# A change to a kernel

A Trainium2 kernel in raw Bass. Each change is traced through the code before it is run; then its result is given, and at the end why.

## The inputs

From the reference program:

~~~python
D_MODEL = 1024
BATCH = 1
SEQ = 1024
DEPTH = 1
CHUNK = 64
Q_BLOCK = 128
D_PLE = 256
D_MIX = D_MODEL
RET_WIDTH = D_MIX // 2
RET_HEADS = 4
RET_HEAD_DIM = RET_WIDTH // RET_HEADS
MLA_HEADS = 4
MLA_NOPE_DIM = 128
MLA_ROPE_DIM = 64
MLA_V_DIM = (D_MIX - RET_WIDTH) // MLA_HEADS
MLA_QK_DIM = MLA_NOPE_DIM + MLA_ROPE_DIM
Q_LORA = 256
KV_LORA = 128
D_FF = -(-8 * D_MODEL // (3 * 256)) * 256
ROPE_BASE = 10000.0
RMS_EPS = 1e-6
GN_EPS = 1e-5
IN_SIZES = (RET_WIDTH, RET_WIDTH, RET_WIDTH, RET_WIDTH, Q_LORA, KV_LORA, MLA_ROPE_DIM)
IN_COLS = sum(IN_SIZES)
IN_SPLITS = tuple(int(v) for v in np.cumsum(IN_SIZES)[:-1])
kernel_name = "hybrid_retention_mla_block"
_drawn_inputs = setup_inputs
def setup_inputs(seed: int = 0) -> dict:
    key = jax.random.key(seed)
    ks = jax.random.split(key, 20)
    f32 = jnp.float32
    def w(k, shape, fan_in):
        return jax.random.normal(k, shape, f32) * (fan_in ** -0.5)
    def gain(k, shape):
        return 1.0 + 0.02 * jax.random.normal(k, shape, f32)
    start = jax.random.randint(ks[2], (BATCH, 1), 0, 4096, dtype=jnp.int32)
    positions = (start + jnp.arange(SEQ, dtype=jnp.int32)[None, :]).astype(jnp.int32)
    return {
        "x": jax.random.normal(ks[0], (BATCH, SEQ, D_MODEL), f32),
        "p": jax.random.normal(ks[1], (DEPTH, BATCH, SEQ, D_PLE), f32),
        "positions": positions,
        "mix_norm_g": gain(ks[3], (DEPTH, D_MODEL)),
        "w_in": w(ks[4], (DEPTH, D_MODEL, IN_COLS), D_MODEL),
        "q_norm_g": gain(ks[5], (DEPTH, Q_LORA)),
        "w_uq": w(ks[6], (DEPTH, Q_LORA, MLA_HEADS * MLA_QK_DIM), Q_LORA),
        "kv_norm_g": gain(ks[7], (DEPTH, KV_LORA)),
        "w_ukv": w(ks[8], (DEPTH, KV_LORA, MLA_HEADS * (MLA_NOPE_DIM + MLA_V_DIM)), KV_LORA),
        "w_o": w(ks[9], (DEPTH, D_MIX, D_MODEL), D_MIX),
        "ffn_norm_g": gain(ks[10], (DEPTH, D_MODEL)),
        "w_ffn_gate": w(ks[11], (DEPTH, D_MODEL, D_FF), D_MODEL),
        "w_ffn_up": w(ks[12], (DEPTH, D_MODEL, D_FF), D_MODEL),
        "w_ffn_down": w(ks[13], (DEPTH, D_FF, D_MODEL), D_FF),
        "ple_norm_g": gain(ks[14], (DEPTH, D_MODEL)),
        "w_ple_gate": w(ks[15], (DEPTH, D_MODEL, D_MODEL), D_MODEL),
        "w_ple_proj": w(ks[16], (DEPTH, D_PLE, D_MODEL), D_PLE),
        "final_norm_g": gain(ks[17], (D_MODEL,)),
    }
def setup_inputs(seed=0):
    import zlib
    import numpy as np
    out = dict(_drawn_inputs(seed))
    spreads = {}
    factors = {'mix_norm_g': 3.549,
     'q_norm_g': 8.0,
     'kv_norm_g': 8.0,
     'ffn_norm_g': 4.538,
     'ple_norm_g': 8.0,
     'final_norm_g': 2.872}
    for name, (base, spread) in spreads.items():
        noise = np.random.default_rng([zlib.crc32(name.encode()), seed]).standard_normal(out[name].shape)
        drawn = base * np.exp(spread * noise) if base else spread * noise
        out[name] = __import__('jax').numpy.asarray(drawn.astype(out[name].dtype))
    for name, factor in factors.items():
        out[name] = (out[name] * factor).astype(out[name].dtype)
    return out
~~~

## The kernel

This version passes the check below. Parts that the changes do not touch are left out, as marked.

~~~python
from contextlib import ExitStack
import numpy as np
import concourse.bass as bass
from concourse import mybir
F32 = mybir.dt.float32
F32R = mybir.dt.float32r
I32 = mybir.dt.int32
U16 = mybir.dt.uint16
ALU = mybir.AluOpType
ACT = mybir.ActivationFunctionType
AXX = mybir.AxisListType.X
P = 128
S = 1024
D = 1024
T = S // P
K = D // P
CHUNK = 64
HEADS = 4
HD = 128
ROPE = 64
QL, KVL = 256, 128
MLA_IN = QL + KVL + ROPE
QK = HD + ROPE
FF = 2816
GROUP = 2
NG = FF // P // GROUP
PLE = 256
HALF = 512
EPS, GN_EPS = 1e-6, 1e-5
SCALE = float(QK) ** -0.5
MASKED = -3.0e38
TWO_PI = 2.0 * np.pi
PI_A = 6.28125
PI_B = float(np.float32(np.floor((TWO_PI - PI_A) * 2.0 ** 18) / 2.0 ** 18))
PI_C = float(TWO_PI - PI_A - PI_B)
ROUND = 1.5 * 2.0 ** 23
C_IDENT, C_INV, C_DEC = 0, P, P + 64
C_KDEC = C_DEC + HEADS * P
C_CDEC = C_KDEC + HEADS
C_END = C_CDEC + HEADS
def shape_tables():
    table = np.zeros((P, C_END), np.float32)
    table[:, C_IDENT:C_IDENT + P] = np.eye(P)
    half = HD // 2
    scaled = np.float32(-np.log(10000.0)) * np.arange(half, dtype=np.float32) / np.float32(half)
    table[:, C_INV:C_INV + half] = np.exp(scaled)
    log_g = np.log1p(-np.exp2(-5.0 - np.arange(HEADS)))
    i = np.arange(P)
    query_decay = np.zeros((P, HEADS * P), np.float32)
    for h in range(HEADS):
        seen = (i[:, None] // CHUNK) <= (i[None, :] // CHUNK)
        decay = np.exp(log_g[h] * np.abs(i[:, None] - i[None, :])) * seen * HD ** -0.5
        table[:, C_DEC + h * P:C_DEC + (h + 1) * P] = decay
        table[:, C_KDEC + h] = np.exp(log_g[h] * (P - 1.0 - i)) * HD ** -0.5
        table[:, C_CDEC + h] = np.exp(log_g[h] * P)
        query_decay[:, h * P:(h + 1) * P] = np.exp(log_g[h] * (i + 1.0))[None, :]
    return table, query_decay
def build(nc, t_in, out):
    ctx = ExitStack()
    with ctx:
        def sb(name, shape, dt=F32):
            return ctx.enter_context(nc.sbuf_tensor(name, shape, dt))
        def sem(name):
            return ctx.enter_context(nc.semaphore(name))
        X = sb("X", [P, T * D])
        HTH = sb("HTH", [P, K, S], F32R)
        HTL = sb("HTL", [P, K, S], F32R)
        WF = sb("WF", [P, 20480], F32R)
        RAW = sb("RAW", [P, 4096])
        TMP = sb("TMP", [P, 4096])
        TAB = sb("TAB", [P, 2, T, 64])
        CST = sb("CST", [P, C_END])
        GB = sb("GB", [P, D])
        GC = sb("GC", [P, QL + KVL])
        POS = sb("POS", [P, T], I32)
        POSF = sb("POSF", [P, T])
        NEGH = sb("NEGH", [P, 16])
        PIH = sb("PIH", [P, 1])
# ... lines 79 to 84 stand in the diff
        COS, SIN = TAB[:, 0], TAB[:, 1]
        JUNK = TAB[:, :, :, :].rearrange("p a t n -> p (a t n)")
        RET = X[:, 0:T * HALF].rearrange("p (t n) -> p t n", t=T)
        CKV = X[:, T * HALF:2 * T * HALF].rearrange("p (t n) -> p t n", t=T)
        VALL = CKV
        QDEC = GB[:, HALF:2 * HALF]
        def tmp(a, n):
            return TMP[:, a:a + n]
        def bank(b, n=HALF):
            return PS[:, b, 0:n]
        class Norm:
            def __init__(self, name, rows=True, turned=True, split=True):
                self.squares = sem(name + "_squares")
                self.rstd = sem(name + "_rstd")
                if rows:
                    self.normed = sem(name + "_normed")
                if turned:
                    self.turned = sem(name + "_turned")
                if split:
                    self.hi = sem(name + "_hi")
                    self.lo = sem(name + "_lo")
        n_mix, n_ple = Norm("mix", rows=False, turned=False), Norm("ple", rows=False)
        n_ffn, n_out = Norm("ffn", split=False), Norm("final", turned=False, split=False)
        s_att = sem("s_att")
        s_e = [sem(f"s_e{i}") for i in range(4)]
        s_ident, s_const, s_gain, s_gk = sem("s_ident"), sem("s_const"), sem("s_gain"), sem("s_gk")
        s_warm, w_even_hi, w_even_lo = sem("s_warm"), sem("w_even_hi"), sem("w_even_lo")
        s_x = [sem(f"s_x{i}") for i in range(4)]
        s_raw = [sem(f"s_raw{i}") for i in range(4)]
        s_rawb = [sem(f"s_rawb{i}") for i in range(4)]
        w_hi, w_lo = sem("w_hi"), sem("w_lo")
        s_setup, s_tab, s_sin = sem("s_setup"), sem("s_tab"), sem("s_sin")
        lat_done, ckv_out = sem("lat_done"), sem("ckv_out")
        lat_rstd, lat_rows, lat_rope = sem("lat_rstd"), sem("lat_rows"), sem("lat_rope")
        def big(slot, part, k, n=HALF):
            a = slot * 8192 + part * 4096 + k * HALF
            return WF[:, a:a + n]
        def raw(m):
            return RAW[:, (m % 4) * 1024:(m % 4) * 1024 + 1024]
        M_LAT, M_RET, M_WO1, M_FFN = 0, 4, 20, 24
        M_PLE = M_FFN + NG * 6
        def arrived(eng, m, more=0):
            eng.wait_ge(s_raw[m % 4], 16 * (m // 4 + 1) + more)
        def split_hi(e, m, dst, src, more=0):
            arrived(e, m, more * 4)
            nc.scalar.copy(dst, src).then_inc(w_hi, 1)
        def split_lo(e, m, dst, hi, src, more=0):
            e.wait_ge(w_hi, m + 1 + more)
            nc.vector.tensor_tensor(dst, src, hi.bitcast(F32), ALU.subtract).then_inc(w_lo, 1)
        def granule_hi(e, g, c, m):
            a = g * 8192 + c * 1024
            split_hi(e, m, WF[:, a:a + 1024], raw(m))
        def granule_lo(e, g, c, m):
            a = g * 8192 + c * 1024
            split_lo(e, m, WF[:, a + 4096:a + 5120], WF[:, a:a + 1024], raw(m))
        def gained_hi(dst, src, gain):
            return nc.scalar.activation(dst, src, ACT.Copy, scale=gain)
        def gained_lo(dst, src, hi, gain):
            return nc.vector.scalar_tensor_tensor(dst, src, gain, hi.bitcast(F32), ALU.mult, ALU.subtract)
        def mixed_hi(gains, g, c, src, n=HALF):
            for i in range(2):
                a = g * 8192 + c * 1024 + i * HALF
                last = gained_hi(WF[:, a:a + n], src[:, i * n:i * n + n], gains[:, 2 * c + i:2 * c + i + 1])
            last.then_inc(w_hi, 1)
        def mixed_lo(gains, g, c, src, n=HALF):
            for i in range(2):
                a = g * 8192 + c * 1024 + i * HALF
                last = gained_lo(WF[:, a + 4096:a + 4096 + n], src[:, i * n:i * n + n], WF[:, a:a + n],
                                 gains[:, 2 * c + i:2 * c + i + 1])
            last.then_inc(w_lo, 1)
        def product(dst, tile, slot, n=HALF, before=None):
            tok = slice(tile * P, tile * P + P)
            for k in range(K):
                if before:
                    before(k)
                w_h, w_l = big(slot, 0, k, n), big(slot, 1, k, n)
                nc.tensor.matmul(dst, HTH[:, k, tok], w_h, start=(k == 0), stop=False)
                nc.tensor.matmul(dst, HTH[:, k, tok], w_l, start=False, stop=False)
                last = nc.tensor.matmul(dst, HTL[:, k, tok], w_h, start=False, stop=(k == K - 1))
            return last
        def words_of(x):
            return x.bitcast(U16).rearrange("p (n b) -> p b n", b=2)
        def halves(x):
            return x.rearrange("p (b n) -> p b n", b=2)
        def blocks(x):
            return x.rearrange("p (c n) -> p c n", n=P)
# ... lines 171 to 209 left out
        def sp_1(e):
# ... lines 211 to 238 left out
            sp_head_weights(e, 0, 0)
            turned(5)
            sp_head_weights(e, 0, 1)
            rows(3)
            turned(6)
            sp_head_weights(e, 0, 2)
            sp_head_weights(e, 0, 3)
# ... lines 246 to 345 left out
            link(nc.vector.tensor_scalar(turns, ang, 1.0 / TWO_PI, ROUND, ALU.mult, ALU.add))
            link(nc.vector.tensor_scalar(turns, turns, ROUND, None, ALU.subtract))
            link(nc.vector.scalar_tensor_tensor(ang, turns, -PI_A, ang, ALU.mult, ALU.add))
        N_FIRST, N_TAB = 5, 9
        def tables_act(e):
            e.wait_ge(s_tab, N_TAB)
            turns = tmp(1536, 512).rearrange("p (t n) -> p t n", t=T)
            nc.scalar.activation(SIN, COS, ACT.Sin).then_inc(s_sin, 1)
            e.wait_ge(s_sin, 1)
            nc.scalar.activation(COS, turns, ACT.Sin, bias=PIH[:, 0:1], scale=-1.0).then_inc(s_sin, 1)
        def dve_1(e):
            def weights_lo(c):
                e.wait_ge(w_hi, M_RET + c + 1)
                mixed_lo(GK, 0, c, raw(c))
            def low(t, k=0, n=K):
                e.wait_ge(n_mix.hi, 2 * t + (k + n) // 4)
                d = slice(t * P, t * P + P)
                nc.vector.tensor_tensor(HTL[:, k:k + n, d], rows_turned(t)[:, k:k + n], HTH[:, k:k + n, d].bitcast(F32),
                                        ALU.subtract).then_inc(n_mix.lo, n // 4)
            def slices(c):
                for i in range(2):
                    a = 8192 + c * 1024 + i * HALF
                    e.wait_ge(w_hi if i else w_even_hi, c + 1)
                    gained_lo(WF[:, a + 4096:a + 4096 + MLA_IN], raw(c)[:, i * MLA_IN:(i + 1) * MLA_IN],
                              WF[:, a:a + MLA_IN], GK[:, 2 * c + i:2 * c + i + 1]).then_inc(w_lo if i else w_even_lo, 1)
            low(0, 0, 4)
            slices(0)
            low(0, 4, 4)
            slices(1)
            slices(2)
            slices(3)
            low(1)
            for t in range(T):
                if t + 2 < T:
                    low(t + 2)
                if t == 2:
                    e.wait_ge(s_const, 16 * 4)
                if t in (3, 4):
                    tables_dve(e, t == 3)
                if 3 <= t <= 6:
                    weights_lo(t - 3)
                if t >= 2:
                    latent_rows(e, t - 2)
            for t in range(T - 2, T):
                latent_rows(e, t)
        def latents_rope(e):
            e.wait_ge(lat_rows, 3 * T)
            z = CKV[:, :, QL + KVL:MLA_IN].rearrange("p t (h n) -> p t h n", h=2)
            a4, b4 = (X[:, c:c + 512].rearrange("p (t h n) -> p t h n", t=T, h=2) for c in (3072, 3584))
            for x, table in ((a4, COS), (b4, SIN)):
                w = table[:, :, 0:64:2].unsqueeze(2).to_broadcast([P, T, 2, 32])
                nc.vector.tensor_tensor(x, z, w, ALU.mult).then_inc(lat_rope, 1)
            e.wait_ge(lat_rope, 2)
            nc.vector.tensor_tensor(z[:, :, 0], a4[:, :, 0], b4[:, :, 1], ALU.subtract).then_inc(lat_rope, 1)
            nc.vector.tensor_tensor(z[:, :, 1], a4[:, :, 1], b4[:, :, 0], ALU.add).then_inc(lat_rope, 1)
            e.wait_ge(lat_rope, 4)
            nc.vector.tensor_copy(CKV[:, :, MLA_IN:HALF], CKV[:, :, QL + KVL:MLA_IN]).then_inc(lat_rope, 1)
        def latent_rows(e, t):
            b = PS[:, LAT_AT[t]]
            e.wait_ge(n_mix.rstd, 2 * t + 2)
            e.wait_ge(ckv_out, 2 * t + 2)
            nc.vector.tensor_scalar(CKV[:, t, QL + KVL:MLA_IN], b[:, QL + KVL:MLA_IN], rstd_of(0, t), None,
                                    ALU.mult).then_inc(lat_rows, 1)
            e.wait_ge(lat_rstd, 4 * t + 4)
            for n, (a, b_end) in enumerate(((0, QL), (QL, QL + KVL))):
                nc.vector.scalar_tensor_tensor(CKV[:, t, a:b_end], b[:, a:b_end], ST[:, 32 + 2 * t + n:33 + 2 * t + n],
                                               GC[:, a:b_end], ALU.mult, ALU.mult).then_inc(lat_rows, 1)
        def idle_products(n):
            for _ in range(n):
                nc.tensor.matmul(bank(7, P), IDLE, IDLE, start=True, stop=True)
        def pe_1(e):
            e.wait_ge(s_setup, 1)
            idle_products(18)
            def first(k):
                if k == 4:
                    e.wait_ge(n_mix.lo, 2)
                e.wait_ge(w_lo if k % 2 else w_even_lo, k // 2 + 1)
            for t in range(T):
                e.wait_ge(n_mix.lo, 2 * t + 2 if t else 1)
                product(bank(LAT_AT[t], MLA_IN), t, 1, MLA_IN, first if t == 0 else None).then_inc(lat_done, 1)
# ... lines 426 to 431 stand in the diff
            return u % T < T - 1
        def states_before(u):
            return u - u // T
        gn_stats, gn_rstd, gn_rows, r_done = (sem("gn_stats"), sem("gn_rstd"),
                                                       sem("gn_rows"), sem("r_done"))
        NR = HEADS * T
        def Z(u):
            return tmp((u % 4) * 512, 512)
        AB = tmp(2048, 512)
        PT2 = [tmp(2560, 128), tmp(2688, 128)]
        ON = [tmp(2816, 128), tmp(2944, 128)]
        QKT = [tmp(3072, 256), tmp(3328, 256)]
        QDT = [tmp(3584, 128), tmp(3712, 128)]
        STATE = tmp(3840, 128)
        KD = [GB[:, c * P:c * P + P] for c in range(4)]
        B_T, B_S, B_KV = 0, 1, 3
        B_O = (2, 6)
        def sp_head_weights(e, h, c):
            w = t_in["w_in"][:, 0:4 * HALF].rearrange("(k p) (s c) -> p k s c", p=P, s=4)
            e.wait_ge(w_lo, 4 * h + c + 1)
# ... lines 452 to 467 stand in the diff
                e.wait_ge(w_lo, m0 + c - 3)
                for k in range(2):
                    e.dma_start(raw(m0 + c)[:, k * HALF:(k + 1) * HALF],
                                w[:, 2 * c + k, half * HALF:(half + 1) * HALF]).then_inc((s_rawb if k else s_raw)[c], 16)
        def spare(t, n=2):
            return RET[:, t:t + n, 3 * P:HALF].bitcast(U16).rearrange("p c (b n) -> p c b n", b=2)
        def latent_blocks(i):
            return CKV[:, i // 2, (i % 2) * 256:(i % 2) * 256 + 256].bitcast(U16).rearrange("p (c n b) -> p c b n", c=2, b=2)
        def latents_split(e, i):
            if i == 0:
                e.wait_ge(lat_rope, 5)
                e.wait_ge(lat_rows, 3 * T)
            nc.gpsimd.tensor_copy(spare(4), latent_blocks(i)).then_inc(lat_words, 1)
        def sp_latents(e, i):
            e.wait_ge(lat_words, 2 * i + 1)
            if i:
                e.wait_ge(lat_words, 2 * i)
            for c in range(2):
                e.dma_start_transpose(spare(6 + c, 1)[:, 0], spare(4 + c, 1)[:, 0].rearrange("p b n -> p (b n)")).then_inc(
                    lat_turned[c], 16)
        def latents_join(e, i):
            for c in range(2):
                e.wait_ge(lat_turned[c], 16 * (i + 1))
            nc.gpsimd.tensor_copy(latent_blocks(i), spare(6)).then_inc(lat_words, 1)
        def latents_hi(e, t):
            if t == 0:
                e.wait_ge(z_proj, NR - T)
            e.wait_ge(lat_words, 4 * t + 4)
            nc.scalar.copy(CT[0][:, :, t * P:t * P + P],
                           CKV[:, t].rearrange("p (k n) -> p k n", k=4)).then_inc(lat_hi, 1)
        def latents_lo(e, t):
            e.wait_ge(lat_hi, t + 1)
            d = slice(t * P, t * P + P)
            nc.vector.tensor_tensor(CT[1][:, :, d], CKV[:, t].rearrange("p (k n) -> p k n", k=4),
                                    CT[0][:, :, d].bitcast(F32), ALU.subtract).then_inc(lat_lo, 1)
        QUERY_BANK, VALUE_BANK = (4, 7) * 4, (5, 0) * 4
        TURN_BANK = (1, 2, 3, 6, 1, 6, 4, 7)
        def latent_queries(e, t):
            free, count = ((z_out, 2 * NR - 2), (a_w_lo, 2))[t] if t < 2 else (b_ab, 2 * t - 2)
            if t == 0:
                e.wait_ge(b_w_lo, 2)
            e.wait_ge(lat_lo, t + 1)
            e.wait_ge(free, count)
            tok = slice(t * P, t * P + P)
            three(bank(QUERY_BANK[t], 256), [([CT[x][:, k, tok] for x in range(2)], [WR[y][:, k] for y in range(2)])
                                             for k in range(2)]).then_inc(b_q, 1)
        def latent_values(e, t):
            free, count = ((z_out, 2 * NR), (qk_out, NR))[t] if t < 2 else (b_v_out, t - 1)
            e.wait_ge(free, count)
            tok = slice(t * P, t * P + P)
            three(bank(VALUE_BANK[t]), [([CT[x][:, 2, tok] for x in range(2)], WV)]).then_inc(b_v, 1)
        def rotary_turn(e, t):
            free, count = ((r_probs, NR), (gn_rows, NR - 1), (r_state, states_before(NR)), (gn_rows, NR),
                           (b_qr, 1), (b_qr, 4), (b_ab, 14), (b_ab, 16))[t]
            e.wait_ge(b_qs, t + 1)
            e.wait_ge(free, count)
            for h in range(HEADS):
                last = nc.tensor.transpose(PS[:, TURN_BANK[t], h * P:h * P + P], QS[t % 2][:, h * P:h * P + P], ident)
            last.then_inc(b_turn, 1)
        def rotary_products(e, t):
            e.wait_ge(b_q, t + 1)
            if t >= 2:
                e.wait_ge(b_rot, 2 * t - 2)
            z = bank(QUERY_BANK[t], 256).rearrange("p (g n) -> p g n", g=2 * HEADS)
            for x, table in ((QA[t % 2], COS), (QB[t % 2], SIN)):
                w = table[:, t, 0:64:2].unsqueeze(1).to_broadcast([P, 2 * HEADS, 32])
                nc.vector.tensor_tensor(x.rearrange("p (g n) -> p g n", g=2 * HEADS), z, w,
                                        ALU.mult).then_inc(b_ab, 1)
        def rotary_sums(e, t):
            a, b, q = (x[t % 2].rearrange("p (h i n) -> p h i n", h=HEADS, i=2) for x in (QA, QB, QRF))
            e.wait_ge(b_ab, 2 * t + 2)
            if t >= 2:
                e.wait_ge(b_qs, t - 1)
            nc.gpsimd.tensor_tensor(q[:, :, 0], a[:, :, 0], b[:, :, 1], ALU.subtract).then_inc(b_rot, 1)
            nc.gpsimd.tensor_tensor(q[:, :, 1], a[:, :, 1], b[:, :, 0], ALU.add).then_inc(b_rot, 1)
        def rotary_high(e, t, engine):
            e.wait_ge(b_rot, 2 * t + 2)
            if t == 0:
                e.wait_ge(qd_out, NR)
            elif t == 1:
                e.wait_ge(r_probs, NR)
            else:
                e.wait_ge(b_turn, t - 1)
            high = QS[t % 2].rearrange("p (h n) -> p h n", h=HEADS)[:, :, 0:64].bitcast(F32R)
            engine(high, QRF[t % 2].rearrange("p (h n) -> p h n", h=HEADS)).then_inc(b_qh, 1)
        def rotary_low(e, t):
            e.wait_ge(b_qh, t + 1)
            qs = QS[t % 2].rearrange("p (h n) -> p h n", h=HEADS)
            nc.vector.tensor_tensor(qs[:, :, 64:128], QRF[t % 2].rearrange("p (h n) -> p h n", h=HEADS), qs[:, :, 0:64],
                                    ALU.subtract).then_inc(b_qs, 1)
        def value_rows(e, t):
            e.wait_ge(b_v, t + 1)
            nc.scalar.copy(VALL[:, t], bank(VALUE_BANK[t])).then_inc(b_v_out, 1)
        def rotary_rows(e, t):
            e.wait_ge(b_turn, t + 1)
            nc.scalar.copy(QRA[:, :, t * P:t * P + P],
                           bank(TURN_BANK[t]).rearrange("p (h n) -> p h n", h=HEADS)).then_inc(b_qr, 1)
        def pe_2(e):
            e.wait_ge(s_ident, 16)
            for s in range(NR + 3):
                if s < 5:
                    e.wait_ge(lat_rows, 3 * (1, 3, 4, 6, 7)[s])
                if s < NR:
                    if s % T == 0:
                        e.wait_ge(w_lo, M_RET + 4 * (s // T + 1))
                    if s >= 2:
                        e.wait_ge(z_out, 2 * (s - 1))
                    def amid(k):
                        if k == 4:
                            query_weights(e, W_QK_AT.index(s - NR + T))
                    product(bank(4 + s % 2), s % T, s // T % 2,
                            before=amid if s - NR + T in W_QK_AT else None).then_inc(z_proj, 1)
                elif s == NR:
# ... lines 581 to 595 stand in the diff
                                     start=True, stop=True).then_inc(r_scores, 1)
                if s > NR:
                    latent_queries(e, s - NR + 1)
                    latent_values(e, s - NR + 1)
                u = s - 3
                if 0 <= u < NR:
                    e.wait_ge(r_probs, u + 1)
                    e.wait_ge(qd_out, u + 1)
                    e.wait_ge(rot, 3 * u + 3)
                    if u:
                        e.wait_ge(r_state, states_before(u))
                    if u >= 2:
                        e.wait_ge(gn_rows, u - 1)
                    V = Z(u)[:, 2 * P:3 * P]
                    last = nc.tensor.matmul(bank(B_O[u % 2], P), PT2[u % 2], V, start=True, stop=(u % T == 0))
                    if u % T:
                        last = nc.tensor.matmul(bank(B_O[u % 2], P), QDT[u % 2], STATE, start=False, stop=True)
                    if carried(u):
                        last = nc.tensor.matmul(bank(B_KV, P), KD[u % 4], V, start=True, stop=True)
                    last.then_inc(r_okv, 1)
                if s == NR:
                    latent_queries(e, 1)
                    latent_values(e, 1)
            rotary_turn(e, 0)
        def act_2(e):
            for s in range(NR + 1):
                if s - NR + T in W_QK_AT:
                    query_weights_hi(e, W_QK_AT.index(s - NR + T))
                if s < NR:
                    e.wait_ge(z_proj, s + 1)
                    if s >= 4:
                        e.wait_ge(r_done, s - 3)
                        e.wait_ge(r_okv, s - 3)
                    b = PS[:, 4 + s % 2]
                    r = rstd_of(0, s % T)
                    nc.scalar.activation(Z(s)[:, 0:3 * P], b[:, 0:3 * P], ACT.Copy, scale=r).then_inc(z_out, 1)
                    nc.scalar.activation(Z(s)[:, 3 * P:4 * P], b[:, 3 * P:4 * P], ACT.Silu, scale=r).then_inc(z_out, 1)
# ... lines 633 to 643 stand in the diff
                    if head:
                        e.wait_ge(z_proj, head * T)
                    arrived(e, M_RET + 4 + 4 * head + c)
                    e.wait_ge(s_rawb[c], 16 * (head + 2))
                    mixed_hi(GK, (head + 1) % 2, c, raw(c))
                if NR - T <= s < NR:
                    latents_hi(e, s - NR + T)
                    latent_weights_hi(e, s - NR + T)
            value_rows(e, 1)
        def pool_2(e):
            e.wait_ge(s_const, 16 * 4)
            for s in range(NR + 3):
                if s < NR:
                    z = Z(s)[:, 0:2 * P].rearrange("p (q h n) -> p q h n", q=2, h=2)
                    ab = AB.rearrange("p (x q h n) -> p x q h n", x=2, q=2, h=2)
                    e.wait_ge(rot_ab, 2 * s + 2)
                    nc.gpsimd.tensor_tensor(z[:, :, 0], ab[:, 0, :, 0], ab[:, 1, :, 1], ALU.subtract).then_inc(rot, 1)
# ... lines 661 to 666 stand in the diff
                    if carried(s):
                        nc.gpsimd.tensor_tensor(KD[s % 4], Z(s)[:, P:2 * P], dec.to_broadcast([P, P]),
                                                ALU.mult).then_inc(rot, 1)
                u = s - 3
                if 0 <= u < NR:
                    e.wait_ge(gn_stats, 2 * u + 2)
                    var, r = ST[:, 65:66], ST[:, 66:67]
                    nc.gpsimd.tensor_tensor(r, var, GNE[:, 0:1], ALU.add).then_inc(gn_rstd, 1)
                    e.wait_ge(gn_rstd, 2 * u + 1)
                    nc.gpsimd.tensor_tensor(r, r, NEGH[:, 0:1], ALU.pow).then_inc(gn_rstd, 1)
                    if s >= NR - 1:
                        rotary_sums(e, s - NR + 1)
                    e.wait_ge(gn_rows, u + 1)
                    head = u // T
                    nc.gpsimd.tensor_tensor(RET[:, u % T, head * HD:(head + 1) * HD], ON[u % 2],
                                            Z(u)[:, 3 * P:4 * P], ALU.mult).then_inc(r_done, 1)
                if 4 <= s < 4 + 2 * T:
# ... lines 684 to 689 stand in the diff
            for s in range(NR + 3):
                if s - NR + T in W_QK_AT:
                    query_weights_lo(e, W_QK_AT.index(s - NR + T))
                if s < NR:
                    z = Z(s)[:, 0:2 * P].rearrange("p (g n) -> p g n", g=4)
                    ab = AB.rearrange("p (x g n) -> p x g n", x=2, g=4)
                    e.wait_ge(z_out, 2 * s + 2)
                    if s:
                        e.wait_ge(rot, 3 * s - 1)
                    for x, table in enumerate((COS, SIN)):
                        w = table[:, s % T].unsqueeze(1).to_broadcast([P, 4, 64])
# ... lines 701 to 709 stand in the diff
                    nc.vector.tensor_tensor(QDT[u % 2], QKT[u % 2][:, 0:P], QDEC[:, head * P:head * P + P],
                                            ALU.mult).then_inc(qd_out, 1)
                u = s - 2
                if 0 <= u < NR:
                    e.wait_ge(r_scores, u + 1)
                    if u >= 2:
                        e.wait_ge(r_okv, u - 1)
                    col = C_DEC + u // T * P
                    nc.vector.tensor_tensor(PT2[u % 2], bank(B_S, P), CST[:, col:col + P], ALU.mult).then_inc(r_probs, 1)
                if NR - T <= s < NR:
                    latents_lo(e, s - NR + T)
                if s > NR:
                    rotary_low(e, s - NR - 1)
                u = s - 3
                if 0 <= u < NR:
                    e.wait_ge(r_okv, u + 1)
                    nc.vector.bn_stats(ST[:, 68:74], bank(B_O[u % 2], P)).then_inc(gn_stats, 1)
                    if u:
                        e.wait_ge(r_state, states_before(u))
                    e.wait_ge(gn_stats, 2 * u + 1)
                    if u % T and carried(u):
                        cross = CST[:, C_CDEC + u // T:C_CDEC + u // T + 1]
                        nc.vector.scalar_tensor_tensor(STATE, STATE, cross, bank(B_KV, P),
                                                       ALU.mult, ALU.add).then_inc(r_state, 1)
                    elif carried(u):
                        nc.vector.tensor_copy(STATE, bank(B_KV, P)).then_inc(r_state, 1)
                    nc.vector.bn_aggr(ST[:, 64:66], ST[:, 68:74]).then_inc(gn_stats, 1)
                    if s >= NR - 1:
                        rotary_products(e, s - NR + 1)
                    e.wait_ge(gn_rstd, 2 * u + 2)
                    if u >= 2:
                        e.wait_ge(r_done, u - 1)
                    nc.vector.tensor_scalar(ON[u % 2], bank(B_O[u % 2], P), ST[:, 64:65], ST[:, 66:67],
                                            ALU.subtract, ALU.mult).then_inc(gn_rows, 1)
                if s < NR - T and s % 2 == 0:
                    head, c = s // T, s % T // 2
                    if head:
                        e.wait_ge(z_proj, head * T)
                    e.wait_ge(w_hi, M_RET + 4 + 4 * head + c + 1)
                    mixed_lo(GK, (head + 1) % 2, c, raw(c))
                if NR - T <= s < NR:
                    latent_weights_lo(e, s - NR + T)
        lat_words = sem("lat_words")
        lat_turned = [sem("lat_turned0"), sem("lat_turned1")]
        lat_hi, lat_lo = sem("lat_hi"), sem("lat_lo")
        b_w, b_w_lo, b_v, b_v_out = sem("b_w"), sem("b_w_lo"), sem("b_v"), sem("b_v_out")
        b_q, b_ab, b_rot, b_qs, b_turn, b_qr = (sem("b_q"), sem("b_ab"), sem("b_rot"), sem("b_qs"),
                                                sem("b_turn"), sem("b_qr"))
        q_w, a_w, a_w_lo = sem("q_w"), sem("a_w"), sem("a_w_lo")
        b_qh, o_w_hi, o_w_lo = sem("b_qh"), sem("o_w_hi"), sem("o_w_lo")
        a_proj, a_hi, a_lo = sem("a_proj"), sem("a_hi"), sem("a_lo")
        a_scores, a_max, a_bias = sem("a_scores"), sem("a_max"), sem("a_bias")
        a_exp, a_prob, a_turn = sem("a_exp"), sem("a_prob"), sem("a_turn")
        a_pt, a_pv, a_o_hi, a_o_lo = sem("a_pt"), sem("a_pv"), sem("a_o_hi"), sem("a_o_lo")
        a_vh = sem("a_vh")
        a_turn_left, a_pt_left = sem("a_turn_left"), sem("a_pt_left")
        rt_turned, rt_hi, rt_lo = sem("rt_turned"), sem("rt_hi"), sem("rt_lo")
        CT = [WF[:, 0:4096].rearrange("p (k n) -> p k n", k=4), WF[:, 4096:8192].rearrange("p (k n) -> p k n", k=4)]
        WS = 16384
        WQ = [WF[:, WS + p * 1024:WS + p * 1024 + 1024].rearrange("p (h k n) -> p h k n", h=HEADS, k=2) for p in range(2)]
        WR = [WF[:, WS + 2048 + p * 1024:WS + 2560 + p * 1024].rearrange("p (k n) -> p k n", k=2) for p in range(2)]
        WV = [WF[:, WS + 2560 + p * 1024:WS + 3072 + p * 1024] for p in range(2)]
        QRA = HTH[:, 0:4]
        QT = [[HTL[:, 0], HTL[:, 1]], [HTL[:, 2], HTL[:, 3]]]
        KT = [CT[0][:, 2], CT[1][:, 2]]
        KR = [CT[0][:, 3], CT[1][:, 3]]
        QA, QB, QRF = ([RAW[:, a:a + 256], RAW[:, a + 256:a + 512]] for a in (2560, 3072, 3584))
        QS = [QDEC, CST[:, C_DEC:C_DEC + HALF]]
        PT = [tmp(2048, 1024), tmp(3072, 1024)]
        VH = GB[:, :].rearrange("p (t n) -> p t n", t=T)
        RAWU = RAW[:, 0:1024].rearrange("p (h k n) -> p h k n", h=HEADS, k=2)
        RAWK = RAW[:, 1024:1536].rearrange("p (h n) -> p h n", h=HEADS)
        RAWR = RAW[:, 1536:2048].rearrange("p (k n) -> p k n", k=2)
        RAWV = RAW[:, 2048:2560]
        RAWO = RAW[:, 2560:3584]
        def three(dst, pairs):
            for i, (a, b) in enumerate(pairs):
                for n, (x, y) in enumerate(((0, 0), (0, 1), (1, 0))):
                    last = nc.tensor.matmul(dst, a[x], b[y], start=(i + n == 0), stop=(i == len(pairs) - 1 and n == 2))
            return last
# ... lines 790 to 867 left out
        def pe_3a(e):
# ... lines 869 to 876 left out
            e.wait_ge(b_v_out, T - 1)
# ... lines 878 to 909 left out
        def pe_scores(e, n):
# ... lines 911 to 913 left out
            if n == 2:
                e.wait_ge(b_v_out, T)
# ... lines 916 to 1088 left out
        def pool_3b(e):
            e.wait_ge(b_v_out, T)
# ... lines 1091 to 1794 left out
        def ring_hi(e, u):
# ... lines 1796 to 1807 left out
            done, count = rows_arrived(u)
            e.wait_ge(done, count)
# ... lines 1810 to 2274 left out
~~~

## The check

Each version is built for the chip and then run in the instruction-level simulator with its race detector on. The run must end, and the outputs must be finite and agree with the reference within bounds. A version can fail by a data race, a semaphore race, a deadlock, NaN or inf, wrong values, a read of memory that it has not written, or a refusal by the build. The simulator fills memory that was never written with NaN and refuses most reads of bytes that still belong to an earlier tile.

## Change 1, to the kernel above

~~~diff
--- before.py
+++ after.py
@@ -79,6 +79,7 @@
         GNE = sb("GNE", [P, 1])
         ST = sb("ST", [P, 128])
         GK = sb("GK", [P, 3 * K])
+        QKW = sb("QKW", [P, 2 * P])
         PS = ctx.enter_context(nc.psum_tensor("PS", [P, 8, HALF], F32))
         ident = CST[:, C_IDENT:C_IDENT + P]
         X3 = X[:, :].rearrange("p (t n) -> p t n", t=T)
@@ -426,6 +427,7 @@
         z_proj, z_out = sem("z_proj"), sem("z_out")
         rot_ab, rot = sem("rot_ab"), sem("rot")
         qk_turned, qk_out, qd_out = sem("qk_turned"), sem("qk_out"), sem("qd_out")
+        qk_words, qk_dma = sem("qk_words"), sem("qk_dma")
         r_scores, r_probs, r_okv = sem("r_scores"), sem("r_probs"), sem("r_okv")
         r_state = sem("r_state")
         def carried(u):
@@ -452,16 +454,37 @@
             for k in range(2):
                 e.dma_start(RAW[:, c * 1024 + k * HALF:c * 1024 + (k + 1) * HALF].rearrange("p (s c) -> p s c", s=4),
                             w[:, 2 * c + k, :, h * HD:(h + 1) * HD]).then_inc((s_rawb if k else s_raw)[c], 16)
+        N_DMA = NR - T
+        QK_HALVES = QKW[:, :].bitcast(U16)
+        def qk_halves_t(u):
+            return Z(u)[:, 0:2 * P].bitcast(U16)
+        def qk_split(e, u):
+            e.wait_ge(rot, 3 * u + 2)
+            nc.gpsimd.tensor_copy(halves(QK_HALVES), words_of(Z(u)[:, 0:2 * P])).then_inc(qk_words, 1)
+        def sp_qk(e, u):
+            e.wait_ge(qk_words, 2 * u + 1)
+            e.wait_ge(rot, 3 * u + 3)
+            e.dma_start_transpose(blocks(qk_halves_t(u)), QK_HALVES).then_inc(qk_dma, 16)
+        def qk_join(e, u):
+            e.wait_ge(qk_dma, 16 * (u + 1))
+            if u >= 2:
+                e.wait_ge(r_scores, u - 1)
+                e.wait_ge(qd_out, u - 1)
+            nc.gpsimd.tensor_copy(words_of(QKT[u % 2]), halves(qk_halves_t(u))).then_inc(qk_words, 1)
+        def qk_ready(e, u):
+            if u < N_DMA:
+                e.wait_ge(qk_words, 2 * u + 2)
+            else:
+                e.wait_ge(qk_out, u - N_DMA + 1)
         def sp_retention(e):
             for c in range(4):
                 sp_head_weights(e, 1, c)
-            sp_head_weights(e, 2, 0)
-            sp_head_weights(e, 2, 1)
-            for i in range(2 * T):
-                sp_latents(e, i)
-                n = (i + 3) // 2
-                if i % 2 and n < 8:
-                    sp_head_weights(e, 2 + n // 4, n % 4)
+            for u in range(N_DMA):
+                sp_qk(e, u)
+                if 3 <= u < 3 + 2 * T:
+                    sp_latents(e, u - 3)
+                if u % 2 == 0 and u < 2 * T:
+                    sp_head_weights(e, 2 + u // T, u % T // 2)
         def sp_out_weights(e, half, m0, which):
             w = t_in["w_o"].rearrange("(k p) n -> p k n", p=P)
             for c in which:
@@ -581,15 +604,15 @@
                     latent_queries(e, 0)
                     latent_values(e, 0)
                 u = s - 1
-                if 0 <= u < NR:
+                if N_DMA <= u < NR:
                     e.wait_ge(rot, 3 * u + 2)
-                    if u:
-                        e.wait_ge(qk_out, u)
+                    if u > N_DMA:
+                        e.wait_ge(qk_out, u - N_DMA)
                     nc.tensor.transpose(PS[:, B_T, 0:P], Z(u)[:, 0:P], ident)
                     nc.tensor.transpose(PS[:, B_T, P:2 * P], Z(u)[:, P:2 * P], ident).then_inc(qk_turned, 1)
                 u = s - 2
                 if 0 <= u < NR:
-                    e.wait_ge(qk_out, u + 1)
+                    qk_ready(e, u)
                     if u:
                         e.wait_ge(r_probs, u)
                     nc.tensor.matmul(bank(B_S, P), QKT[u % 2][:, P:2 * P], QKT[u % 2][:, 0:P],
@@ -633,11 +656,11 @@
                 else:
                     value_rows(e, 0)
                 u = s - 1
-                if 0 <= u < NR:
-                    e.wait_ge(qk_turned, u + 1)
-                    if u >= 2:
-                        e.wait_ge(r_scores, u - 1)
-                        e.wait_ge(qd_out, u - 1)
+                if N_DMA <= u < NR:
+                    e.wait_ge(qk_turned, u - N_DMA + 1)
+                    e.wait_ge(r_scores, u - 1)
+                    e.wait_ge(qd_out, u - 1)
+                    e.wait_ge(qk_words, 2 * N_DMA)
                     nc.scalar.copy(QKT[u % 2], bank(B_T, 2 * P)).then_inc(qk_out, 1)
                 if s < NR - T and s % 2 == 0:
                     head, c = s // T, s % T // 2
@@ -661,6 +684,10 @@
                     nc.gpsimd.tensor_tensor(z[:, :, 1], ab[:, 0, :, 1], ab[:, 1, :, 0],
                                             ALU.add).then_inc(rot, 1 if carried(s) else 2)
                     e.wait_ge(rot, 3 * s + 2)
+                    if 1 <= s <= N_DMA:
+                        qk_join(e, s - 1)
+                    if s < N_DMA:
+                        qk_split(e, s)
                     if s >= 4:
                         e.wait_ge(r_okv, s - 3)
                     dec = CST[:, C_KDEC + s // T:C_KDEC + s // T + 1]
@@ -684,6 +711,8 @@
                     latents_join(e, s - 4)
                 if 3 <= s < 3 + 2 * T:
                     latents_split(e, s - 3)
+        def decayed_at(s):
+            return [u for u in (s - 2, s - 1) if 0 <= u < NR and (u < N_DMA) == (u == s - 2)]
         def dve_2(e):
             e.wait_ge(s_sin, 2)
             e.wait_ge(s_const, 16 * 5)
@@ -701,9 +730,8 @@
                         nc.vector.tensor_tensor(ab[:, x], z, w, ALU.mult).then_inc(rot_ab, 1)
                 if s == 2:
                     latents_rope(e)
-                u = s - 1
-                if 0 <= u < NR:
-                    e.wait_ge(qk_out, u + 1)
+                for u in decayed_at(s):
+                    qk_ready(e, u)
                     if u >= 2:
                         e.wait_ge(r_okv, u - 1)
                     head = u // T
~~~

### Trace

1. The hunks in order.
- `QKW` is added: [P, 256] F32, 1024 bytes per partition.
- Semaphores `qk_words` and `qk_dma` are added.
- `qk_split`, `sp_qk`, `qk_join` and `qk_ready` are added, with `N_DMA = NR - T` = 24. `sp_retention` becomes a loop over 24 units with latents and head weights interleaved.
- PE: the transposes into bank 0 run only for u = 24..31, and scores wait through `qk_ready`.
- ACT: the copy of bank 0 to `QKT` runs only for u = 24..31, counting `qk_out` from 1.
- Pool: join(s-1) and split(s) sit between the rotary sums and the `KD` product.
- DVE: `decayed_at` picks the unit for `QDT`.

2. Space. X, HTH and HTL take 98304, WF 81920, RAW and TMP 32768, TAB 4096, CST 712*4 = 2848, GB 4096, GC 1536, POS and POSF 64, NEGH 64, PIH and GNE 8, ST 512, GK 96. That is 226312, and 227336 with `QKW`. Against 224 KiB = 229376, at most 2040 bytes remain. The old total already stood above 208 KiB in a passing build, so the full 16 KiB scratch reserve is evidently not charged here. Omitted lines could allocate more, but nothing printed exceeds the limit.

3. Is the DMA transpose legal and correctly laid out? It is issued from SP, on 2-byte words, with 128 partitions, into SBUF, as the Trainium skill's DMA page requires. The destination Z(u) starts at multiples of 2048 bytes within TMP. The source `QKW` follows the 4-byte PIH and GNE, so its 32-byte alignment rests on allocator padding that is not shown. Split writes [b, 256], giving q-low, k-low, q-high, k-high blocks of 128. `blocks` gives four 128x128 blocks, and join puts low and high words back into `QKT` as q^T then k^T. The u16 values stay below 2^24, so the copies keep them intact. The layout is right.

4. Does the transpose overwrite Z(u)[:, 0:2P] while something reads it? The readers are DVE's rotary products (before the sums), split(u) and KD(u). `sp_qk` waits `qk_words` 2u+1 and `rot` 3u+3. For u = 7, which is not carried, the second sum adds 2 and gives 24 = 3*7+3. For u = 8 the KD product gives 27. Both are covered.

5. Is `QKW` reused safely? Pool at s = 1 runs join(0), waiting `qk_dma` 16, then split(1). At s = 12 join(11) waits 192 before split(12). At s = 24 join(23) waits 384 and there is no split. One transfer is in flight per `qk_dma` at a time, so the increments cannot mix. The split also waits `rot` 3u+2, which covers Pool reading its own output.

6. `QKT[u % 2]` reuse: join(2) waits `r_scores` 1 and `qd_out` 1. Scores(0) comes at PE s = 2 and QDT(0) at DVE s = 2, while join(2) comes at Pool s = 3. DVE s = 2 needs join(0) from Pool s = 1. No circle arises.

7. `decayed_at`: s = 2 gives [0], s = 24 gives [22], s = 25 gives [23, 24], s = 26 gives [25], s = 32 gives [31]. Each unit occurs once, in order. At s = 25 unit 24 waits `r_okv` 23, from PE s = 25. That PE trip needs `qd_out` 23 from DVE s = 24, so it can proceed.

8. SP order. After `sp_qk(0)`, head weights (2,0) wait `w_lo` 9, which DVE gives at the end of s = 0. At u = 4 `sp_latents(1)` waits `lat_words` 3, from the end of Pool s = 4, and that trip needs only `sp_qk(3)` and `sp_latents(0)`, both issued earlier. At u = 14, (3,3) waits `w_lo` 16, from DVE s = 14. Latents run at u = 3..18, all 16. All these transposes share the SP stream; transposes from other queues are not visible here.

9. Handover at u = 24. PE s = 25 transposes after `rot` 74. ACT s = 25 waits `qk_turned` 1, `r_scores` 23, `qd_out` 23 and `qk_words` 48. The first three come from PE s = 25, PE s = 24 and DVE s = 24, and join(23) makes 48. `qk_out` becomes 1, which `qk_ready(24)` asks for. The last unit, u = 31, copied at ACT s = 32, makes `qk_out` 8.

10. Do all waits on `qk_out` use the new numbering? Its printed waiters are `qk_ready`, the transposes' `e.wait_ge(qk_out, u - N_DMA)`, and one outside the diff, in `latent_values`: `free, count = ((z_out, 2 * NR), (qk_out, NR))[t] if t < 2 else (b_v_out, t - 1)`. For t = 1 this protects bank `VALUE_BANK[1]` = 0, the `B_T` bank. `NR` is `HEADS * T` = 32. Before the change ACT raised `qk_out` 32 times, so the count was exact.

11. The only printed increment is `nc.scalar.copy(QKT[u % 2], bank(B_T, 2 * P)).then_inc(qk_out, 1)`, now under `if N_DMA <= u < NR`. It runs 8 times, so the final value is 8 and the wait asks for 32. PE reaches it at s = 32, in the closing `if s == NR: latent_queries(e, 1)` and `latent_values(e, 1)`. PE stops there. Then `b_v` never reaches 2, ACT's `value_rows(e, 1)` waits for ever, and PE never starts s = 33, so DVE's wait for the `r_okv` of unit 30 also hangs.

12. Can a left-out line supply the missing 24? An extra increment there would have had to exist in the old code, where 32 were already given by the copies; nothing printed suggests one. The other bank guards, such as `(r_probs, NR)` and `qd_out` with `NR`, still get 32 increments.

13. Weighing. The new transfers, buffers and handover close. The stale count on `qk_out` is met on every schedule at PE s = 32, with no earlier race found. A build refusal over `QKW` alignment or space remains a small possibility. The forecast is a hang: PE waits for `qk_out` 32 while it stays at 8.

Verdict before the run: it deadlocks (chance of passing: 3 in 100).

### Result

The version deadlocked.

~~~text
DeadlockException: Deadlock detected!
simulate(): machine quiescent with 14 timeline(s) still parked — deadlock:
  Core 0: PE is stuck at I-8264 (Matmult, kernel.py:816): qk_out (Sem155) is 8 and must be >= 32. Everything found on this core that adds to it has run; ACT I-2532 (TensorCopy, kernel.py:664) is the last in program order.
  Core 0: PL is stuck at I-1410 (TensorTensor, kernel.py:701): gn_stats (Sem163) is 60 and must be >= 62. DVE I-4894 (BNStats, kernel.py:754) would add 1, but comes 3 instructions after I-4889, where DVE is stuck; 3 more instructions would add to it.
  Core 0: SP is stuck at I-279 (DMACopy, kernel.py:831): b_qs (Sem179) is 0 and must be >= 8. DVE I-4892 (TensorTensor, kernel.py:579) would add 1, but comes 2 instructions after I-4889, where DVE is stuck; 7 more instructions would add to it.
  Core 0: DVE is stuck at I-4889 (EventSemaphore, just before kernel.py:
~~~

## Trying a fix

Steps 10 and 11 found this fault: the PE line, `qk_out` 8 against 32, is the stale `(qk_out, NR)` in `latent_values`. The repair must ask for `NR - N_DMA`, the eight remaining copies; no other printed wait keeps the old numbering.

~~~diff
--- before.py
+++ after.py
@@ -536,5 +536,5 @@
                                              for k in range(2)]).then_inc(b_q, 1)
         def latent_values(e, t):
-            free, count = ((z_out, 2 * NR), (qk_out, NR))[t] if t < 2 else (b_v_out, t - 1)
+            free, count = ((z_out, 2 * NR), (qk_out, NR - N_DMA))[t] if t < 2 else (b_v_out, t - 1)
             e.wait_ge(free, count)
             tok = slice(t * P, t * P + P)
~~~

`NR - N_DMA` is 8, reached only when ACT has copied unit 31 out of bank 0, so `latent_values(e, 1)` proceeds and still cannot overwrite that bank early. `N_DMA` is assigned before the function runs. No space or order is added. The remaining risk is a fault in the later phases, which the stopped run never reached; their left-out lines likely do not depend on `qk_out`. A pass is expected. Chance of passing: 88 in 100.

The patched version passed the check.

The run confirms the forecast: the corrected count lets PE pass and shows no second fault. The patch cures the fault and takes back no part of the change: it alters only the count, and the value product still waits for the last copy out of bank 0. The forecast's remark on the later phases' left-out lines was a guess, marked as likely. The patched version was not run on a chip.

## Why change 1 failed

The rule comes from the code and the message: a wait above the total of its increments never ends. Before the change the copy of unit 31 was the last increment, so the count protected its read of the bank. The Trainium skill's page on debugging hangs names unsatisfiable semaphore waits as a usual cause, so a chip would hang too (not run).

The trace in hindsight. The trace's forecast was right, by the right cause. One claim in step 11 is false: "so DVE's wait for the `r_okv` of unit 30 also hangs". At s = 33 DVE first meets `e.wait_ge(r_scores, u + 1)` with u = 31, which asks for 32 while PE has given 31, so the `r_okv` wait is never reached. Steps 2 and 3 left allocation and the alignment of `QKW` open; both versions got through the build, and the patched version passed the check, which also settles layout and handover for the simulator. Steps 8 and 12 leaned on left-out lines, about transposes from other queues and about further increments; the message confirms that there are no further increments. Step 12 also calls the `qd_out` wait with `NR` a bank guard, which is false: in `rotary_high` it guards `QS[0]`, which is `QDEC` in SBUF, though its count of 32 is still reached.

To carry over. When a change removes increments of a semaphore or moves them to another path, search every wait on that semaphore, those outside the changed hunks and table entries such as `(qk_out, NR)` included, and compare each count with the increments that remain and with the one that the wait must follow.
